# A change to a kernel

A Trainium2 kernel in raw Bass. Each change is traced through the code before it is run; then its result is given, and at the end why.

## The inputs

From the reference program:

~~~python
D_MODEL = 1024
BATCH = 1
SEQ = 256
DEPTH = 1
PLE_DIM = 256
EPS = 1e-6
GLA_HEADS = 4
GLA_DK = D_MODEL // 2 // GLA_HEADS
GLA_DV = D_MODEL // GLA_HEADS
GLA_RANK = 16
GLA_TAU = 16.0
GLA_CHUNK = 64
GLA_QK_W = GLA_HEADS * GLA_DK
GLA_V_W = GLA_HEADS * GLA_DV
ATT_GROUPS = ((128, 1), (512, 4), (2048, 16))
ATT_HEADS_PER_GROUP = 4
ATT_HEAD_DIM = 128
N_ATT_GROUPS = len(ATT_GROUPS)
N_ATT_HEADS = N_ATT_GROUPS * ATT_HEADS_PER_GROUP
ATT_W = ATT_HEADS_PER_GROUP * ATT_HEAD_DIM
ATT_BLOCK = 128
REL_BUCKETS = 32
REL_MAX_DIST = 2048
D_FF = 4 * D_MODEL
NEG_INF = -1e30
SPLIT_SIZES = (GLA_QK_W, GLA_QK_W, GLA_V_W, GLA_V_W, GLA_RANK,
               N_ATT_GROUPS * 3 * ATT_W, 2 * D_MODEL)
IN_COLS = sum(SPLIT_SIZES)
DEPTH_2 = 2
CHUNK = 64
N_MIXERS = 2
N_CONV_LAYERS = (DEPTH_2 + 1) // 2
N_MLA_LAYERS = DEPTH_2 // 2
D_FF_2 = 2816
FFN_RES_WEIGHT = 0.5
CONV_WIDTH = 31
N_HEADS = 8
QK_NOPE = 128
QK_ROPE = 64
V_HEAD = 128
Q_LORA = 512
KV_LORA = 256
Q_BLOCK = 128
def setup_inputs(seed=0):
    out = dict(first_inputs(seed))
    for name, value in second_inputs(seed + 1).items():
        if name != "x":
            out[name + "_2"] = value
    return out
def setup_inputs(seed=0):
    import zlib
    import numpy as np
    out = dict(_drawn_inputs(seed))
    spreads = {}
    factors = {'ln1': 3.483,
     'b_a': 3.555,
     'gla_gn': 7.559,
     'ln2': 3.054,
     'ln3': 54.508,
     'ffn_norm1_2': 5.117,
     'mix_norm_2': 4.343,
     'ffn_norm2_2': 5.973,
     'conv_norm_2': 4.15,
     'mla_q_norm_2': 8.0,
     'mla_kv_norm_2': 8.0,
     'final_norm_2': 8.084}
    for name, (base, spread) in spreads.items():
        noise = np.random.default_rng([zlib.crc32(name.encode()), seed]).standard_normal(out[name].shape)
        drawn = base * np.exp(spread * noise) if base else spread * noise
        out[name] = __import__('jax').numpy.asarray(drawn.astype(out[name].dtype))
    for name, factor in factors.items():
        out[name] = (out[name] * factor).astype(out[name].dtype)
    return out
~~~

## The kernel

This version passes the check below. Parts that the changes do not touch are left out, as marked.

~~~python
from contextlib import ExitStack
import numpy as np
import concourse.bass as bass
from concourse import mybir
F32 = mybir.dt.float32
F32R = mybir.dt.float32r
I32 = mybir.dt.int32
ACT = mybir.ActivationFunctionType
ALU = mybir.AluOpType
AX_X = mybir.AxisListType.X
P = 128
D = 1024
T = 256
NT = T // P
NC = D // P
EPS = 1e-6
# ... lines 17 to 23 stand in the diff
ATT_GROUPS = ((128, 1), (512, 4), (2048, 16))
ATT_G, ATT_H, HD = 3, 4, 128
# ... lines 26 to 29 left out
CONV_W = 31
MLA_H, NOPE, ROPE, VH, Q_LORA, KV_LORA = 8, 128, 64, 128, 512, 256
# ... lines 32 to 40 left out
GAIN_AT, _n = {}, 0
for _name, _c in GAINS:
    GAIN_AT[_name] = _n
# ... lines 44 to 73 left out
    def __init__(self, name, src, groups, kns, moving, evac, layout="F", width=W, loop=None):
        self.name, self.src, self.groups, self.kns = name, src, groups, kns
        self.moving, self.evac, self.layout, self.width, self.loop = moving, evac, layout, width, loop
# ... lines 77 to 81 left out
        first, per, turns = self.loop
# ... lines 83 to 85 left out
    def block(self, g, j):
        return self.block0 + g * len(self.kns) + j
def program(nc, a, out):
    with ExitStack() as ctx:
        def sb(name, shape, dt=F32):
            return ctx.enter_context(nc.sbuf_tensor(name, shape, dt))
        def sem(name):
            return ctx.enter_context(nc.semaphore(name))
        guard = nc.sbuf_tensor("plain", [P, 64, T], F32)
        plain = guard.__enter__()
        guard.__exit__(None, None, None)
        parts = sb("parts", [P, 32, 2, T], F32R)
# ... lines 98 to 102 left out
        val = sb("val", [P, 2, T])
        t1 = sb("t1", [P, 2, T])
        work = sb("work", [P, 5, T])
        t2, gated = work[:, 0:2, :], work[:, 2:4, :]
# ... lines 107 to 109 left out
        rstd = sb("rstd", [P, T])
# ... lines 111 to 113 left out
        ident = sb("ident", [P, P])
        ones = sb("ones", [P, P])
        tri = sb("tri", [P, P])
        flip = sb("flip", [P, P])
        gain = sb("gain", [P, GAIN_N])
        taps = sb("taps", [P, NC, CONV_W])
# ... lines 120 to 122 left out
        consts = sb("consts", [P, 2])
        blast = sb("blast", [P, 16])
        sbias = sb("sbias", [P, 2, ATT_G, T])
        logit = sb("logit", [P, 9 * P])
# ... lines 127 to 133 stand in the diff
        onehot = probT[0:REL_BUCKETS + 1, :]
        posi = t1[:, 1, :].bitcast(I32)
        bias_dram = nc.dram_tensor("bias_rows", (ATT_G, ATT_H, BIAS_N), F32, kind="Internal").ap()
# ... lines 137 to 142 stand in the diff
            return plain[:, u:u + n, :].rearrange("p a b -> p (a b)")
        def bcast(ap, n):
# ... lines 145 to 148 left out
        def cols(ap, at=0, width=W):
            v = rows(ap)
            return lambda g, k, n: [(0, width, v[:, k:k + n, bass.ds(g * width + at, width)])]
# ... lines 152 to 162 left out
        K8 = [4, 4]
        K22 = [3, 3, 3, 3, 3, 3, 2, 2]
        K32 = [4] * 8
        def from_xa(k):
            return xa[:, k, :, :]
        def from_parts(c):
            return lambda k: parts[:, c + k, :, :]
        phases = []
        def add(*args, **kw):
            phases.append(Phase(*args, **kw))
        add("ha", wide(w_in, COL_HA, P), 1, K8, from_xa, ("ha",), width=P)
        add("gla_q", cols(w_in, 0), 2, K8, from_xa, ("keep", 0))
# ... lines 175 to 190 stand in the diff
        def ffn(w, i, nxt):
            add(f"{w}_up{i}", pair_cols(a[f"{w}_w1_2"][i], a[f"{w}_w3_2"][i]), 2 * FF2 // W, K8, from_xa,
# ... lines 193 to 196 left out
        pw1 = a["conv_w_pw1_2"][0]
# ... lines 198 to 214 left out
        by = {p.name: p for p in phases}
# ... lines 216 to 235 left out
        after = {"w_out": "mlp1", "mlp2": "w_pg", "pw2": "ffn2_up0", "ffn1_down0": "pw1", "ffn2_down0": "ffn1_up1",
                 "ffn1_down1": "mla_a", "w_o": "ffn2_up1"}
        norms, pairs, sums = {}, {}, 0
# ... lines 239 to 244 left out
        pair_of = {"w_out": "mlp1", "mlp2": "w_pg", "w_pp": "ln_f", "ffn1_down0": "pw1", "pw2": "ffn2_up0",
                   "ffn2_down0": "ffn1_up1", "ffn1_down1": "mla_a", "w_o": "ffn2_up1", "ffn2_down1": "final"}
        norm_at = {"gla_q": "w_in", "mlp1": "mlp1", "w_pg": "w_pg", "ffn1_up0": "ffn1_up0", "pw1": "pw1",
# ... lines 248 to 253 stand in the diff
        s_p = sem("s_p")
        s_rel = sem("s_rel")
# ... lines 256 to 266 left out
        new_x = sem("new_x")
# ... lines 268 to 272 left out
        kept = sem("kept")
# ... lines 274 to 277 left out
        s_pe = sem("s_pe")
        s_dv = sem("s_dv")
        s_ac = sem("s_ac")
        order = {"pe": {}, "dv": {}, "ac": {}}
# ... lines 282 to 302 stand in the diff
            e.wait_ge(s_dv, order["dv"][n])
        def ac_did(e, n):
            e.wait_ge(s_ac, order["ac"][n])
        def locate(s):
            return blocks[s]
        block = ctx.enter_context(nc.Block())
        @block.sync
        def _(sp):
            at = 0
            for name, n in GAINS:
                v = a[name]
                v = v if len(v.shape) == 1 else v.rearrange("a n -> (a n)")
                sp.dma_start(gain_rows[at:at + n, :], v.rearrange("(c p) -> c p", p=P)).then_inc(s_rows, 16)
# ... lines 316 to 356 left out
        def _(pe):
# ... lines 358 to 401 left out
            def transpose_to(dst, src, n=P):
                return nc.tensor.transpose(dst, src, ident[0:n, 0:n])
# ... lines 404 to 426 left out
            def gla_step(k):
# ... lines 428 to 468 left out
                if k == 4:
# ... lines 470 to 483 left out
                    last.then_inc(s_pe, 1)
                if k == 5:
                    dv_did(pe, "osq")
                    for h in range(GLA_H):
                        for vh in range(2):
# ... lines 489 to 548 stand in the diff
                        with pe.Fori(0, turns) as i:
                            for g in groups:
                                product_group(p, g, i, len(groups), False)
                        continue
                    for g in groups:
                        product_group(p, g, None, 0, g == 0)
                        if g == 0 and p.name in norm_at:
# ... lines 556 to 566 stand in the diff
                                for t in range(NT):
                                    last = transpose_to(misc[:, 0, k * T + t * P:k * T + (t + 1) * P],
                                                        plain[:, 40 + t, k * P:(k + 1) * P])
# ... lines 570 to 579 stand in the diff
                    norm_sum_step("ckv", token=True)
                if p.name == "ukv_v":
                    pe.wait_ge(kept, by["ukv_v"].kept0 + 4)
                    for n in range(2):
                        for c in range(2):
                            last = mm(misc[:, n, c * T:(c + 1) * T], ropec[:, 1:1 + P], plain[:, 28 + 2 * n + c, :],
# ... lines 586 to 594 stand in the diff
                for t in range(NT):
                    n = k * NT + t
                    last = transpose_to(misc_flat[:, t * D + k * P:t * D + (k + 1) * P],
                                        plain[:, 8 + k, t * P:(t + 1) * P])
            last.then_inc(s_pe, 1)
        @block.scalar
        def _(act):
            act_fn = nc.scalar.activation
            mine = [0]
            def step(ins):
                mine[0] += 1
                ins.then_inc(actq, 1)
                act.wait_ge(actq, mine[0])
            sides = [0]
            def settle():
                sides[0] += 1
                act.wait_ge(s_ac, sides[0])
            def round_block(p, g, j, s0, i):
                slot, kn = s0 % RING, p.kns[j]
                act.wait_ge(raw_landed[s0 % RAW], lin(landed[s0], 16 * RING // RAW, i))
                if s0 >= RING:
                    act.wait_ge(used, lin(s0 - RING + 1, RING, i))
# ... lines 617 to 628 stand in the diff
                nch = p.width // P
                act.wait_ge(used, lin(p.block(g, len(p.kns) - 1) + 1, RING if i is not None else 0, i))
                if G >= 2:
                    act.wait_ge(val_done, lin(G - 1, per, i))
                nc.scalar.copy(lohalf[:, G % 2, 0:nch, :], ps[:, G % 2, 0:nch, T:2 * T]).then_inc(lohalf_done, 1)
            def square_pair(name, c, src):
                q = pairs[name][0] + c
                act.wait_ge(new_x, q + 1)
                if q >= 2:
                    act.wait_ge(summed, q - 1)
                act_fn(sq[:, q % 2, :, :], src, ACT.Square).then_inc(squared, 1)
# ... lines 640 to 665 left out
            def gla_step(k):
# ... lines 667 to 671 left out
                if k == 1:
                    dv_did(act, "b")
                    act_fn(flat(40, 4), flat(36, 4), ACT.Exp)
                    act_fn(flat(44, 4), flat(36, 4), ACT.Exp, scale=-1.0).then_inc(s_ac, 1)
# ... lines 676 to 678 left out
                    act_fn(flat(48, 4), flat(48, 4), ACT.Exp).then_inc(s_ac, 1)
                    settle()
                if k == 2:
                    pe_did(act, "koutT")
                    dv_did(act, "gla_in")
                    nc.scalar.copy(flat(40, 4), misc_flat[:, 1024:2048]).then_inc(s_ac, 1)
                    settle()
                if k == 4:
                    pe_did(act, "o")
                    nc.scalar.copy(flat(24, 8), misc_flat[:, :]).then_inc(s_ac, 1)
# ... lines 689 to 709 stand in the diff
                square_pair("w_in", c, x[:, 2 * c:2 * c + 2, :])
            dv_did(act, "trig")
            act_fn(sin[:, :], root[:, :], ACT.Sin, scale=0.5)
            act_fn(cos[:, :], rstd[:, :], ACT.Sin, scale=-0.5, bias=consts[:, 1:2]).then_inc(s_ac, 1)
            settle()
            for p in phases:
                for groups, turns in p.segments():
# ... lines 717 to 723 left out
                    for g in groups:
                        for j in range(len(p.kns)):
# ... lines 726 to 738 stand in the diff
                    for c in range(4):
                        square_pair("ffn1_up0", c, x[:, 2 * c:2 * c + 2, :])
                if p.name == "pw1":
# ... lines 742 to 745 left out
                    act_fn(units(10, 8), units(10, 8), ACT.Silu).then_inc(s_ac, 1)
                    settle()
                if p.name == "mla_kr":
# ... lines 749 to 756 stand in the diff
            vec = nc.vector
            TT, TS, STT = vec.tensor_tensor, vec.tensor_scalar, vec.scalar_tensor_tensor
            mine = [0]
            loop = [None, 0]
            def step(ins):
                mine[0] += 1
                ins.then_inc(dve, 1)
                v.wait_ge(dve, lin(mine[0], loop[1], loop[0]))
            def done(name, ins):
                ins.then_inc(s_dv, 1)
                v.wait_ge(s_dv, order["dv"][name])
            def keep(p, g, ins):
                ins.then_inc(kept, 1)
                v.wait_ge(kept, p.kept0 + g + 1)
            def rest_block(p, g, j, s0, i):
                slot, kn = s0 % RING, p.kns[j]
                v.wait_ge(hi_done, lin(s0 + 1, RING, i))
# ... lines 774 to 785 stand in the diff
                    ins = TS(dst[:, c, 0, :], src[:, c, :], gain[:, at + c:at + c + 1], None, ALU.mult)
# ... lines 787 to 790 left out
            def split(dst, src, n):
                step(vec.tensor_copy(dst[:, :, 0, :], src))
                TT(dst[:, :, 1, :], src, dst[:, :, 0, :].bitcast(F32), ALU.subtract).then_inc(ready, n)
            def norm_step(name, dst=rstd, token=False):
# ... lines 795 to 797 left out
                vec.reciprocal(dst[:, :], root[:, :]).then_inc(norm_read, 1)
# ... lines 799 to 805 left out
            def evacuate(p, g, i, per):
# ... lines 807 to 816 left out
                if kind == "keep_sq":
                    name, c = ("cq" if g < 2 else "ckv"), g % 2
                    TT(units(2 * g, 2), val[:, :, :], r2, ALU.mult).then_inc(new_x, 1)
                    v.wait_ge(new_x, pairs[name][0] + c + 1)
                if kind == "keep_tok":
                    for t in range(NT):
                        ins = TS(plain[:, p.evac[1] + 2 * g + t, :], val[:, t, :], rstd_tok[:, t:t + 1], None, ALU.mult)
                    keep(p, g, ins)
                if kind == "func":
# ... lines 826 to 828 left out
                    TT(t1[:, :, :], val[:, :, :], r2, ALU.mult).then_inc(gate_in, 1)
                    v.wait_ge(gate_in, n + 1)
                if kind in ("swiglu", "glu") and g % 2 == 0:
                    n = p.gate0 + g // 2
                    v.wait_ge(gate_out, lin(n, per // 2, i))
                    TT(t1[:, :, :], val[:, :, :], r2, ALU.mult).then_inc(gate_in, 1)
# ... lines 835 to 851 stand in the diff
                    u = p.evac[1] + 2 * g
                    step(TT(units(u, 2), val[:, :, :], units(u, 2), ALU.mult))
                if kind == "mix":
# ... lines 855 to 863 stand in the diff
                        split_gained(xa[:, 2 * g:2 * g + 2, :, :], xs, p.evac[2] + 2 * g, 2)
                if kind == "ple":
                    v.wait_ge(gate_out, by["w_pg"].gate0 + 4)
                    xs = x[:, 2 * g:2 * g + 2, :]
# ... lines 868 to 874 stand in the diff
                    pe_did(v, "z")
# ... lines 876 to 897 left out
                if k == 3:
# ... lines 899 to 901 left out
                    for n in (1, 2):
                        pe_did(v, f"upd{n}")
                        for h in range(GLA_H):
                            at = (n % 2) * 1024 + h * GLA_DV
                            ins = STT(plain[:, 52 + n * 4 + h, :], plain[:, 48 + n * 4 + h, :],
# ... lines 907 to 909 left out
                if k == 4:
                    ac_did(v, "o")
                    done("osq", TT(flat(32, 8), flat(24, 8), flat(24, 8), ALU.mult))
# ... lines 913 to 920 stand in the diff
                        at = GAIN_AT["gla_gn"] + c
# ... lines 922 to 939 stand in the diff
            pe_did(v, "tapsT")
            done("taps", vec.tensor_copy(taps[:, :, :], ps[:, 0, 1, 0:256].rearrange("p (c j) -> p c j", c=NC)
                                         [:, :, 0:CONV_W]))
# ... lines 943 to 946 left out
            for c in range(4):
                pe_did(v, f"xT{c}")
                vec.tensor_copy(x[:, 2 * c:2 * c + 2, :], misc[:, c, :].rearrange("p (k t) -> p k t", k=2)
                                ).then_inc(new_x, 1)
                v.wait_ge(new_x, c + 1)
                split_gained(xa[:, 2 * c:2 * c + 2, :, :], x[:, 2 * c:2 * c + 2, :], GAIN_AT["ln1"] + 2 * c, 2)
# ... lines 953 to 959 stand in the diff
            step(vec.tensor_copy(ang, posi))
# ... lines 961 to 970 left out
            step(TS(cos[:, :], ang, -2.0, 1.0, ALU.mult, ALU.add))
# ... lines 972 to 986 stand in the diff
                                for j in range(len(p.kns)):
# ... lines 988 to 993 left out
                    for g in groups:
# ... lines 995 to 998 left out
                        if p.name == "w_pg" and g == 2:
                            pe_did(v, "pT")
# ... lines 1001 to 1014 stand in the diff
                    for c in range(4):
                        xs = x[:, 2 * c:2 * c + 2, :]
                        step(TT(t2[:, :, :], xs, bcast(rstd[:, :], 2), ALU.mult))
                        at = GAIN_AT["ln_f"] + 2 * c
                        TS(x[:, 2 * c, :], t2[:, 0, :], gain[:, at:at + 1], None, ALU.mult)
                        TS(x[:, 2 * c + 1, :], t2[:, 1, :], gain[:, at + 1:at + 2], None, ALU.mult
                           ).then_inc(new_x, 1)
                        v.wait_ge(new_x, pairs["ffn1_up0"][0] + c + 1)
# ... lines 1023 to 1040 stand in the diff
                        at = GAIN_AT["conv_norm_2"] + c
                        ins = STT(plain[:, 10 + c, :], plain[:, 10 + c, :], gain[:, at:at + 1], rstd[:, :],
# ... lines 1043 to 1049 left out
                    done("cqn", vec.tensor_copy(stat[:, 6:7], consts[:, 0:1]))
                    norm_step("ckv", rstd2, token=True)
                    split_gained(parts[:, 8:10, :, :], units(4, 2), GAIN_AT["mla_kv_norm_2"], 2)
                    done("ckvn", vec.tensor_copy(stat[:, 6:7], consts[:, 0:1]))
                if p.name == "ukv_v":
                    for n in range(2):
# ... lines 1056 to 1060 left out
                        ins = TT(q, q, t1[:, :, :], ALU.add)
# ... lines 1062 to 1065 left out
                    step(TT(t1[:, 0, :], misc[:, 2, 0:T], sin[:, :], ALU.mult))
                    step(TT(plain[:, 6, :], plain[:, 6, :], cos[:, :], ALU.mult))
# ... lines 1068 to 1075 stand in the diff
                at = GAIN_AT["final_norm_2"] + c
                ins = STT(plain[:, 8 + c, :], x[:, c, :], gain[:, at:at + 1], rstd[:, :], ALU.mult, ALU.mult)
# ... lines 1078 to 1081 left out
        def _(pl):
            gp = nc.gpsimd
            mine = [0]
            def step(ins):
                mine[0] += 1
                ins.then_inc(pool, 1)
                pl.wait_ge(pool, mine[0])
# ... lines 1089 to 1158 left out
~~~

## The check

Each version is built for the chip and then run in the instruction-level simulator with its race detector on. The run must end, and the outputs must be finite and agree with the reference within bounds. A version can fail by a data race, a semaphore race, a deadlock, NaN or inf, wrong values, a read of memory that it has not written, or a refusal by the build. The simulator fills memory that was never written with NaN and refuses most reads of bytes that still belong to an earlier tile. The race detector takes semaphore waits and drains, with what follows from them, as order. Queue order serves between TensorE's matmuls and transposes, except in the row-tile case below; on another engine it does not order a compute instruction's write after an earlier compute instruction's read, whatever the distance. It also counts as data races, when nothing orders them, two engines on one PSUM bank and 32-partition quadrant, reads included; two matmuls from different row tiles of one tiling mode into one bank and quadrant; and two Pool instructions in which different Q7 cores both read or both write the same 16 partitions, the cores being counted from each operand's start partition. A wait on an engine's compute instruction covers its earlier compute instructions. Most reads of SBUF or PSUM bytes last written under another tensor's name are refused, padding included.

## Change 1, to the kernel above

~~~diff
--- before.py
+++ after.py
@@ -17,7 +17,8 @@
 W = 256
 RAW = 4
 RING = 8
-AHEAD = 5
+ROUND_AHEAD = 7
+REST_AHEAD = 5
 PLE = 256
 GLA_H, GLA_DK, GLA_DV, GLA_RANK, GLA_CHUNK = 4, 128, 256, 16, 64
 GLA_QK, GLA_V = GLA_H * GLA_DK, GLA_H * GLA_DV
@@ -127,7 +128,7 @@
         probT = work[:, :, :].rearrange("p a b -> p (a b)")[:, 0:9 * P]
         wa2 = sbias[0:GLA_RANK + 1, 1, 0:2, :].rearrange("p a b -> p (a b)")
         ha = sbias[0:32, 1, 2, :]
-        stat = sb("stat", [P, 8])
+        stat = sb("stat", [P, 16])
         gain_rows = logit[0:GAIN_N, 0:P]
         dw_rows = logit[0:CONV_W, P:P + D]
         relrow = t1[0:REL_BUCKETS + 1, 0, 0:ATT_G * ATT_H]
@@ -137,6 +138,12 @@
         ps = ctx.enter_context(nc.psum_tensor("ps", [P, 2, 2, 512], F32))
         misc = ctx.enter_context(nc.psum_tensor("misc", [P, 4, 512], F32))
         misc_flat = misc[:, :, :].rearrange("p a b -> p (a b)")
+        def diag(c, j):
+            n = (c - 5) * CONV_W + j
+            if n < 9:
+                return logit[:, n * P:(n + 1) * P]
+            n -= 9
+            return plain[:, 18 + n // 2, (n % 2) * P:(n % 2 + 1) * P]
         def units(u, n=1):
             return plain[:, u:u + n, :]
         def flat(u, n=1):
@@ -175,16 +182,17 @@
         add("gla_k", cols(w_in, GLA_QK), 2, K8, from_xa, ("keep", 4))
         add("gla_v", cols(w_in, 2 * GLA_QK), 4, K8, from_xa, ("keep_tok", 8), layout="T")
         add("hr", cols(w_in, 2 * GLA_QK + GLA_V), 4, K8, from_xa, ("func", ACT.Silu, 16))
-        for g in range(ATT_G):
+        for g in (2, 0, 1):
             at, u = COL_ATT + g * 3 * ATT_W, 24 + 12 * g
             add(f"att_q{g}", cols(w_in, at), 2, K8, from_xa, ("keep", u, float(HD) ** -0.5))
             add(f"att_k{g}", cols(w_in, at + ATT_W), 2, K8, from_xa, ("keep", u + 4))
             add(f"att_v{g}", cols(w_in, at + 2 * ATT_W), 2, K8, from_xa, ("keep_tok", u + 8), layout="T")
         add("gates", cols(w_in, COL_GATE), 8, K8, from_xa, ("func", ACT.Sigmoid, 0))
-        add("y_gla", cols(a["w_o_gla"][0]), 4, K8, from_parts(12), ("times", 0))
-        add("y_att", cols(a["w_o_attn"][0]), 4, [4], from_parts(20), ("mix", 0, 8, 24))
-        add("w_out", cols(a["w_out"][0]), 4, K8, from_parts(24), ("resid", 1.0, GAIN_AT["ln2"]))
-        add("mlp1", cols(a["w_mlp1"][0]), 16, K8, from_xa, ("relu2",), loop=(1, 4, 3))
+        add("y_gla", cols(a["w_o_gla"][0]), 4, K8, lambda k: parts[:, (12 if k < 4 else 14) + k, :, :], ("times", 0))
+        add("y_att", cols(a["w_o_attn"][0]), 4, [4], from_parts(24), ("mix", 0, 8))
+        add("w_out", cols(a["w_out"][0]), 4, K8, lambda k: parts[:, (8 if k < 4 else 24) + k, :, :],
+            ("resid", 1.0, GAIN_AT["ln2"]))
+        add("mlp1", cols(a["w_mlp1"][0]), 16, K8, from_xa, ("relu2",), loop=(4, 4, 2))
         add("mlp2", cols(a["w_mlp2"][0]), 4, K32, from_parts(0), ("resid", 1.0, GAIN_AT["ln3"]))
         add("w_pg", cols(a["w_pg"][0]), 4, K8, from_xa, ("func", ACT.Sigmoid, 0))
         add("w_pp", cols(a["w_pp"][0]), 4, [2], from_parts(16), ("ple", 0))
@@ -248,6 +256,19 @@
                    "ffn2_up0": "ffn2_up0", "ffn1_up1": "ffn1_up1", "mla_a": "mla_a", "ffn2_up1": "ffn2_up1",
                    "ha": "w_in"}
         del norm_at["gla_q"]
+        upad = flat(0, 9)[:, 0:NC * (T + CONV_W - 1)].rearrange("p (c t) -> p c t", c=NC)
+        def softmax_places(ng, par):
+            n, at = ng * P, par * 3 * P
+            return (logit[:, at:at + n], logit[:, at + n:at + 3 * n], probT[:, at:at + n],
+                    probT[:, at + n:at + 3 * n], stat[:, 8 * par:8 * par + 6])
+        def logit_banks(ng, par):
+            if ng == 1:
+                return misc[:, par, 0:P], misc[:, par, P:3 * P]
+            return misc[:, 0, 0:ng * P], misc_flat[:, 512:512 + 2 * ng * P]
+        def probT_banks(ng, par):
+            if ng == 1:
+                return misc[:, 2 + par, 0:P], misc[:, 2 + par, P:3 * P]
+            return logit_banks(ng, par)
         s_rows = sem("s_rows")
         s_setup = sem("s_setup")
         s_x = sem("s_x")
@@ -282,21 +303,29 @@
         def name_steps(engine, names):
             for n in names:
                 order[engine][n] = len(order[engine]) + 1
-        heads = [f"att{h}" for h in range(ATT_H)]
-        mheads = [f"mla{h}" for h in range(MLA_H)]
+        def one_ahead(first, others):
+            names = [f"mla0.{first}"]
+            for h in range(MLA_H):
+                names += [f"mla{h + 1}.{first}"] if h + 1 < MLA_H else []
+                names += [f"mla{h}.{s}" for s in others]
+            return names
         name_steps("pe", ["gainT", "tapsT", "rel"] + [f"xT{c}" for c in range(4)]
-                   + ["z", "cum", "scores", "koutT", "upd0", "upd1", "upd2", "o", "osum"]
-                   + [f"{h}.{s}" for h in heads for s in ("qk", "pT", "pv")]
-                   + ["pT"] + ["rope_q0", "rope_q1", "rope_k"]
-                   + [f"{h}.{s}" for h in mheads for s in ("qk", "pT", "pv")] + ["outT"])
+                   + ["z", "cum", "scores", "koutT", "upd0", "upd1", "upd2", "o", "osum", "att0.qk"]
+                   + [n for h in range(3) for n in (f"att{h}.pT", f"att{h}.pv", f"att{h + 1}.qk")]
+                   + ["att3.pT", "att3.pv", "pT", "conv5", "conv6", "conv7", "rope_q0", "rope_q1", "rope_k"]
+                   + one_ahead("qk", ("pT", "pv")) + ["outT"])
+        mla_dv = ["mla0.max"]
+        for h in range(MLA_H):
+            mla_dv += [f"mla{h + 1}.max"] if h + 1 < MLA_H else []
+            mla_dv += [f"mla{h}.norm"] + ([f"mla{h - 1}.o"] if h else [])
         name_steps("dv", ["gain", "taps", "rel", "trig", "setup", "z", "abs", "log", "b", "blast", "gla_in", "attn"]
                    + ["st0", "st1", "st2", "osq", "og"]
-                   + [f"{h}.{s}" for h in heads for s in ("max", "norm", "o")]
-                   + ["ple_free", "lnf", "conv", "convn", "cqn", "ckvn", "rope_q", "rope_k"]
-                   + [f"{h}.{s}" for h in mheads for s in ("max", "norm", "o")] + ["final", "out"])
+                   + [f"att{h}.{s}" for h in range(ATT_H) for s in ("max", "norm", "o")]
+                   + ["ple_free", "lnf", "glu", "conv", "convn", "cqn", "ckvn", "rope_q", "rope_k"]
+                   + mla_dv + ["mla7.o", "final", "out"])
         name_steps("ac", ["trig", "log", "expb", "expd", "ktok", "o", "oroot"]
-                   + [f"{h}.{s}" for h in heads for s in ("exp", "pT")]
-                   + ["conv"] + [f"{h}.{s}" for h in mheads for s in ("exp", "pT")])
+                   + [f"att{h}.{s}" for h in range(ATT_H) for s in ("exp", "pT")]
+                   + ["diag5", "diag6", "diag7", "conv"] + one_ahead("exp", ("pT",)))
         def pe_did(e, n):
             e.wait_ge(s_pe, order["pe"][n])
         def dv_did(e, n):
@@ -489,60 +518,61 @@
                             last = mm(misc_flat[:, h * T:(h + 1) * T], ones[:, :], plain[:, 32 + 2 * h + vh, :],
                                       start=(vh == 0), stop=(vh == 1), skip_group_check=True)
                     last.then_inc(s_pe, 1)
-            def attend(name, step, ng, qk, value, bias):
+            def attend(name, step, ng, qk, value, bias, masked=0, par=0):
+                l0, l1, p0, p1, _ = softmax_places(ng, par)
                 if step == "qk":
+                    o0, o1 = logit_banks(ng, par)
                     for g in range(ng):
-                        for t, o in ((0, misc[:, 0, g * P:(g + 1) * P]),
-                                     (1, misc[:, 1 + g // 2, (g % 2) * T:(g % 2) * T + T])):
+                        for t, o in ((0, o0[:, g * P:(g + 1) * P]), (1, o1[:, g * T:(g + 1) * T])):
                             terms = qk(g)
                             for n, (q, k) in enumerate(terms):
                                 mm(o, q[:, t * P:(t + 1) * P], k[:, 0:(t + 1) * P], start=(n == 0), stop=False,
                                    skip_group_check=True)
-                            last = mm(o, flip[:, :], bias[:, g, (1 - t) * P:T], start=False, stop=True,
+                            m = masked * t
+                            last = mm(o[:, m:], flip[:, :], bias[:, g, (1 - t) * P + m:T], start=False, stop=True,
                                       skip_group_check=True)
                     last.then_inc(s_pe, 1)
                 if step == "pT":
                     dv_did(pe, f"{name}.norm")
-                    for n in range(3 * ng):
-                        o = misc[:, 0, n * P:(n + 1) * P] if n < ng else misc_flat[:, 512 + (n - ng) * P:
-                                                                                   512 + (n - ng + 1) * P]
-                        last = transpose_to(o, logit[:, n * P:(n + 1) * P])
+                    o0, o1 = probT_banks(ng, par)
+                    for o, l, tiles in ((o0, l0, ng), (o1, l1, 2 * ng)):
+                        for n in range(tiles):
+                            last = transpose_to(o[:, n * P:(n + 1) * P], l[:, n * P:(n + 1) * P])
                     last.then_inc(s_pe, 1)
                 if step == "pv":
                     ac_did(pe, f"{name}.pT")
-                    o = misc[:, 3, 0:T]
+                    o = misc[:, 3, 0:T] if ng > 1 else ps[:, 0, par, 0:T]
                     for g in range(ng):
-                        mm(o[:, 0:P], value(g, 0), probT[:, g * P:(g + 1) * P], start=(g == 0), stop=False,
+                        mm(o[:, 0:P], value(g, 0), p0[:, g * P:(g + 1) * P], start=(g == 0), stop=False,
                            skip_group_check=True)
                     for g in range(ng):
                         for t in range(NT):
-                            n = ng + 2 * g + t
-                            last = mm(o[:, P:T], value(g, t), probT[:, n * P:(n + 1) * P],
+                            n = 2 * g + t
+                            last = mm(o[:, P:T], value(g, t), p1[:, n * P:(n + 1) * P],
                                       start=False, stop=(g == ng - 1 and t == 1), skip_group_check=True)
                     last.then_inc(s_pe, 1)
             def att_head(h, step):
                 if step == "qk":
                     pe.wait_ge(s_bias[h % 2], 16 * (h // 2 + 1))
                     if h == 0:
-                        pe.wait_ge(kept, by["att_v2"].kept0 + 2)
+                        pe.wait_ge(kept, by["att_v1"].kept0 + 2)
                         dv_did(pe, "og")
-                    else:
-                        dv_did(pe, f"att{h - 1}.o")
+                if step == "pv" and h:
+                    dv_did(pe, f"att{h - 1}.o")
                 attend(f"att{h}", step, ATT_G, lambda g: [(plain[:, 24 + 12 * g + h, :], plain[:, 28 + 12 * g + h, :])],
                        lambda g, t: plain[:, 32 + 12 * g + 2 * (h // 2) + t, (h % 2) * P:(h % 2) * P + P],
                        sbias[:, h % 2, :, :])
             def mla_head(h, step):
-                if step == "qk":
-                    if h == 0:
-                        dv_did(pe, "rope_k")
-                    else:
-                        dv_did(pe, f"mla{h - 1}.o")
+                if step == "qk" and h == 0:
+                    dv_did(pe, "rope_k")
+                if step == "pv" and h >= 2:
+                    dv_did(pe, f"mla{h - 2}.o")
                 r = (h % 2) * ROPE
                 attend(f"mla{h}", step, 1,
                        lambda g: [(plain[:, 20 + h, :], plain[:, 32 + h, :]),
                                   (plain[r:r + ROPE, 28 + h // 2, :], plain[r:r + ROPE, 6, :])],
                        lambda g, t: plain[:, 40 + 2 * (h // 2) + t, (h % 2) * P:(h % 2) * P + P],
-                       sbias[:, 0, 0:1, :])
+                       sbias[:, 0, 0:1, :], P, h % 2)
             for p in phases:
                 for groups, turns in p.segments():
                     if turns is not None:
@@ -556,11 +586,10 @@
                             norm_sum_step(norm_at[p.name], token=p.name == "ha")
                         if p.name == "hr":
                             gla_step(g)
-                        if p.name == "gates" and g % 2 == 0:
-                            att_head(g // 2, "qk")
-                        if p.name == "gates" and g % 2 == 1:
-                            att_head(g // 2, "pT")
-                            att_head(g // 2, "pv")
+                        if (p.name == "gates" and g % 2 == 0 and g) or (p.name == "y_gla" and g == 0):
+                            att_head(g // 2 - 1 if g else 3, "pv")
+                        if p.name == "gates":
+                            att_head(g // 2, "pT" if g % 2 else "qk")
                         if p.name == "w_pg" and g == 2:
                             pe.wait_ge(s_p, 16)
                             for k in range(2):
@@ -570,10 +599,18 @@
                             last.then_inc(s_pe, 1)
                 if p.name == "hr":
                     gla_step(4)
+                if p.name == "att_q2":
                     gla_step(5)
                 if p.name == "w_pp":
                     norm_sum_step("ln_f")
                 if p.name == "pw1":
+                    dv_did(pe, "glu")
+                    for c in range(5, NC):
+                        ac_did(pe, f"diag{c}")
+                        for j in range(CONV_W):
+                            last = mm(misc_flat[:, (c - 5) * T:(c - 4) * T], diag(c, j), upad[:, c, j:j + T],
+                                      start=(j == 0), stop=(j == CONV_W - 1), skip_group_check=True)
+                        last.then_inc(s_pe, 1)
                     norm_sum_step("conv")
                 if p.name == "mla_kr":
                     norm_sum_step("cq")
@@ -586,9 +623,12 @@
                                       start=(c == 0), stop=(c == 1), skip_group_check=True)
                         last.then_inc(s_pe, 1)
                     mm(misc[:, 2, 0:T], ropec[:, 1:1 + P], plain[:, 6, :], start=True, stop=True).then_inc(s_pe, 1)
+                    mla_head(0, "qk")
                     for h in range(MLA_H):
-                        for step in ("qk", "pT", "pv"):
-                            mla_head(h, step)
+                        if h + 1 < MLA_H:
+                            mla_head(h + 1, "qk")
+                        mla_head(h, "pT")
+                        mla_head(h, "pv")
             norm_sum_step("final")
             dv_did(pe, "final")
             for k in range(NC):
@@ -617,12 +657,12 @@
                 nc.scalar.copy(wsplit[:, slot, 0:kn, 0, 0:p.width], raw[:, s0 % RAW, 0:kn, 0:p.width]
                                ).then_inc(hi_done, 1)
             def ahead(p, g, j, i):
-                s = p.block(g, j) + AHEAD
+                s = p.block(g, j) + ROUND_AHEAD
                 if i is None:
                     if s < len(blocks):
                         round_block(*locate(s), s, None)
                 else:
-                    o = g * len(p.kns) + j + AHEAD
+                    o = g * len(p.kns) + j + ROUND_AHEAD
                     round_block(p, o // len(p.kns), o % len(p.kns), s, i)
             def take_lohalf(p, g, i, per):
                 G = p.group0 + g
@@ -689,21 +729,24 @@
                     settle()
                 if k == 5:
                     pe_did(act, "osum")
-                    act_fn(flat(48, 4), misc_flat[:, 0:1024], ACT.Sqrt, bias=consts[:, 0:1], scale=1.0 / GLA_DV
+                    act_fn(flat(44, 4), misc_flat[:, 0:1024], ACT.Sqrt, bias=consts[:, 0:1], scale=1.0 / GLA_DV
                            ).then_inc(s_ac, 1)
                     settle()
-            def attend(name, ng):
-                n0 = ng * P
-                dv_did(act, f"{name}.max")
-                act_fn(logit[:, 0:n0], misc[:, 0, 0:n0], ACT.Exp, bias=stat[:, 2:3], accum_out=stat[:, 4:5])
-                act_fn(logit[:, n0:3 * n0], misc_flat[:, 512:512 + 2 * n0], ACT.Exp, bias=stat[:, 3:4],
-                       accum_out=stat[:, 5:6]).then_inc(s_ac, 1)
-                settle()
-                pe_did(act, f"{name}.pT")
-                nc.scalar.copy(probT[:, 0:n0], misc[:, 0, 0:n0])
-                nc.scalar.copy(probT[:, n0:3 * n0], misc_flat[:, 512:512 + 2 * n0]).then_inc(s_ac, 1)
-                settle()
-            for s in range(AHEAD):
+            def attend(name, ng, what, par=0):
+                l0, l1, p0, p1, st = softmax_places(ng, par)
+                if what == "exp":
+                    dv_did(act, f"{name}.max")
+                    o0, o1 = logit_banks(ng, par)
+                    act_fn(l0, o0, ACT.Exp, bias=st[:, 2:3], accum_out=st[:, 4:5])
+                    act_fn(l1, o1, ACT.Exp, bias=st[:, 3:4], accum_out=st[:, 5:6]).then_inc(s_ac, 1)
+                    settle()
+                if what == "pT":
+                    pe_did(act, f"{name}.pT")
+                    o0, o1 = probT_banks(ng, par)
+                    nc.scalar.copy(p0, o0)
+                    nc.scalar.copy(p1, o1).then_inc(s_ac, 1)
+                    settle()
+            for s in range(ROUND_AHEAD):
                 round_block(*locate(s), s, None)
             act.wait_ge(const_ready, 1)
             for c in range(4):
@@ -726,13 +769,22 @@
                             ahead(p, g, j, None)
                         if g == 0 and p.name in norm_at:
                             norm_step(norm_at[p.name], token=p.name == "ha")
+                        if p.name == "gates" and g % 2 == 1:
+                            attend(f"att{g // 2}", ATT_G, "exp")
+                        if (p.name == "gates" and g % 2 == 0 and g) or (p.name == "y_gla" and g == 0):
+                            attend(f"att{g // 2 - 1 if g else 3}", ATT_G, "pT")
                         evacuate(p, g, None, 0)
                         if p.name == "hr":
                             gla_step(g)
-                        if p.name == "gates" and g % 2 == 1:
-                            attend(f"att{g // 2}", ATT_G)
+                        if p.name == "pw1" and g in (1, 3, 5):
+                            c = 5 + g // 2
+                            for j in range(CONV_W):
+                                last = act_fn(diag(c, j), ident[:, :], ACT.Copy, scale=taps[:, c, j:j + 1])
+                            last.then_inc(s_ac, 1)
+                            settle()
                 if p.name == "hr":
                     gla_step(4)
+                if p.name == "att_q2":
                     gla_step(5)
                 if p.name == "w_pp":
                     norm_step("ln_f")
@@ -749,8 +801,11 @@
                     norm_step("cq", Q_LORA)
                     norm_step("ckv", KV_LORA, token=True)
                 if p.name == "ukv_v":
+                    attend("mla0", 1, "exp", 0)
                     for h in range(MLA_H):
-                        attend(f"mla{h}", 1)
+                        if h + 1 < MLA_H:
+                            attend(f"mla{h + 1}", 1, "exp", (h + 1) % 2)
+                        attend(f"mla{h}", 1, "pT", h % 2)
             norm_step("final")
         @block.vector
         def _(v):
@@ -774,12 +829,12 @@
                 TT(wsplit[:, slot, 0:kn, 1, 0:p.width], raw[:, s0 % RAW, 0:kn, 0:p.width],
                    wsplit[:, slot, 0:kn, 0, 0:p.width].bitcast(F32), ALU.subtract).then_inc(lo_done, 1)
             def ahead(p, g, j, i):
-                s = p.block(g, j) + AHEAD
+                s = p.block(g, j) + REST_AHEAD
                 if i is None:
                     if s < len(blocks):
                         rest_block(*locate(s), s, None)
                 else:
-                    o = g * len(p.kns) + j + AHEAD
+                    o = g * len(p.kns) + j + REST_AHEAD
                     rest_block(p, o // len(p.kns), o % len(p.kns), s, i)
             def split_gained(dst, src, at, n):
                 for c in range(n):
@@ -835,17 +890,17 @@
                     v.wait_ge(gate_in, lin(n + 1, per // 2, i))
                 if kind in ("swiglu", "glu") and g % 2 == 1:
                     n, c = p.gate0 + g // 2, lin(g - 1, per, i)
-                    step(TT(t2[:, :, :], val[:, :, :], r2, ALU.mult))
+                    if kind == "glu":
+                        step(TT(t2[:, :, :], val[:, :, :], r2, ALU.mult))
                     v.wait_ge(gate_out, lin(n + 1, per // 2, i))
                     if kind == "glu":
                         step(TT(upad[:, g - 1:g + 1, CONV_W - 1:], t2[:, :, :], gated[:, :, :], ALU.mult))
                     else:
-                        step(TT(t2[:, :, :], t2[:, :, :], gated[:, :, :], ALU.mult))
+                        step(TT(t2[:, :, :], val[:, :, :], gated[:, :, :], ALU.mult))
                         split(parts[:, bass.ds(c, 2), :, :], t2[:, :, :], 2)
                 if kind == "relu2":
                     c = lin(2 * g, 2 * per, i)
-                    step(STT(t1[:, :, :], val[:, :, :], 0.0, r2, ALU.max, ALU.mult))
-                    step(TT(t2[:, :, :], t1[:, :, :], t1[:, :, :], ALU.mult))
+                    step(STT(t2[:, :, :], val[:, :, :], 0.0, val[:, :, :], ALU.max, ALU.mult))
                     split(parts[:, bass.ds(c, 2), :, :], t2[:, :, :], 2)
                 if kind == "times":
                     v.wait_ge(gate_out, by["gates"].gate0 + 8)
@@ -855,9 +910,14 @@
                     u, w = p.evac[1] + 2 * g, p.evac[2] + 2 * g
                     step(TT(t2[:, :, :], val[:, :, :], units(w, 2), ALU.mult))
                     step(TT(t2[:, :, :], t2[:, :, :], units(u, 2), ALU.add))
-                    split(parts[:, p.evac[3] + 2 * g:p.evac[3] + 2 * g + 2, :, :], t2[:, :, :], 2)
+                    c = (8 if g < 2 else 24) + 2 * g
+                    split(parts[:, c:c + 2, :, :], t2[:, :, :], 2)
                 if kind == "resid":
                     xs = x[:, 2 * g:2 * g + 2, :]
+                    if p.name == "mlp2" or "_down" in p.name:
+                        if g == 0 and p.name == "mlp2":
+                            step(TT(rstd[:, :], rstd[:, :], rstd[:, :], ALU.mult))
+                        step(TT(val[:, :, :], val[:, :, :], r2, ALU.mult))
                     STT(xs, val[:, :, :], p.evac[1], xs, ALU.mult, ALU.add).then_inc(new_x, 1)
                     v.wait_ge(new_x, pairs[pair_of[p.name]][0] + g + 1)
                     if p.evac[2] is not None:
@@ -868,7 +928,6 @@
                     step(TT(t2[:, :, :], val[:, :, :], units(2 * g, 2), ALU.mult))
                     TT(xs, xs, t2[:, :, :], ALU.add).then_inc(new_x, 1)
                     v.wait_ge(new_x, pairs[pair_of[p.name]][0] + g + 1)
-            upad = flat(0, 9)[:, 0:NC * (T + CONV_W - 1)].rearrange("p (c t) -> p c t", c=NC)
             def gla_step(k):
                 b3 = flat(36, 4).rearrange("p (h c t) -> p h c t", h=GLA_H, c=4)
                 if k == 0:
@@ -913,8 +972,8 @@
                 if k == 5:
                     v.wait_ge(gate_out, by["hr"].gate0 + 4)
                     ac_did(v, "oroot")
-                    step(vec.reciprocal(flat(48, 4), flat(48, 4)))
-                    rg = plain[:, 48:52, :].unsqueeze(2).to_broadcast([P, 4, 2, T])
+                    step(vec.reciprocal(flat(44, 4), flat(44, 4)))
+                    rg = plain[:, 44:48, :].unsqueeze(2).to_broadcast([P, 4, 2, T])
                     o4 = flat(24, 8).rearrange("p (h v t) -> p h v t", h=4, v=2)
                     step(TT(o4, o4, rg, ALU.mult))
                     for c in range(NC):
@@ -922,18 +981,22 @@
                         ins = STT(units(16 + c)[:, 0, :], units(24 + c)[:, 0, :], gain[:, at:at + 1],
                                   units(16 + c)[:, 0, :], ALU.mult, ALU.mult)
                     done("og", ins)
-            def attend(name, ng, dst):
-                n0 = ng * P
-                pe_did(v, f"{name}.qk")
-                vec.tensor_reduce(stat[:, 0:1], misc[:, 0, 0:n0], AX_X, ALU.max)
-                step(vec.tensor_reduce(stat[:, 1:2], misc_flat[:, 512:512 + 2 * n0], AX_X, ALU.max))
-                done(f"{name}.max", TS(stat[:, 2:4], stat[:, 0:2], -1.0, None, ALU.mult))
-                ac_did(v, f"{name}.exp")
-                step(vec.reciprocal(stat[:, 0:2], stat[:, 4:6]))
-                TS(logit[:, 0:n0], logit[:, 0:n0], stat[:, 0:1], None, ALU.mult)
-                done(f"{name}.norm", TS(logit[:, n0:3 * n0], logit[:, n0:3 * n0], stat[:, 1:2], None, ALU.mult))
-                pe_did(v, f"{name}.pv")
-                done(f"{name}.o", vec.tensor_copy(dst, misc[:, 3, 0:T]))
+            def attend(name, ng, what, dst=None, par=0):
+                l0, l1, _, _, st = softmax_places(ng, par)
+                if what == "max":
+                    pe_did(v, f"{name}.qk")
+                    o0, o1 = logit_banks(ng, par)
+                    vec.tensor_reduce(st[:, 0:1], o0, AX_X, ALU.max)
+                    step(vec.tensor_reduce(st[:, 1:2], o1, AX_X, ALU.max))
+                    done(f"{name}.max", TS(st[:, 2:4], st[:, 0:2], -1.0, None, ALU.mult))
+                if what == "norm":
+                    ac_did(v, f"{name}.exp")
+                    step(vec.reciprocal(st[:, 0:2], st[:, 4:6]))
+                    TS(l0, l0, st[:, 0:1], None, ALU.mult)
+                    done(f"{name}.norm", TS(l1, l1, st[:, 1:2], None, ALU.mult))
+                if what == "o":
+                    pe_did(v, f"{name}.pv")
+                    done(f"{name}.o", vec.tensor_copy(dst, misc[:, 3, 0:T] if ng > 1 else ps[:, 0, par, 0:T]))
             v.wait_ge(const_ready, 1)
             pe_did(v, "gainT")
             done("gain", vec.tensor_copy(gain[:, :], ps[:, 0, 0, 0:GAIN_N]))
@@ -953,7 +1016,7 @@
                 if c == 0:
                     for s in range(3):
                         rest_block(*locate(s), s, None)
-            for s in range(3, AHEAD):
+            for s in range(3, REST_AHEAD):
                 rest_block(*locate(s), s, None)
             ang, turn = val[:, 0, :], val[:, 1, :]
             v.wait_ge(s_setup, 16 * 6)
@@ -972,15 +1035,15 @@
             done("setup", vec.tensor_copy(sin[:, :], turn))
             for p in phases:
                 if p.name == "y_gla":
-                    split(parts[:, 12:20, :, :], units(16, 8), 8)
-                    split(parts[:, 20:24, :, :], units(60, 4), 4)
+                    split(parts[:, 12:16, :, :], units(16, 4), 4)
+                    split(parts[:, 18:22, :, :], units(20, 4), 4)
                 if p.name == "pw1":
                     v.wait_ge(used, p.block0)
                     step(vec.memset(upad[:, :, 0:CONV_W - 1], 0.0))
                 for groups, turns in p.segments():
                     if turns is not None:
                         base = mine[0]
-                        per_turn = {"relu2": 3 * 4, "swiglu": 3 * 2}[p.evac[0]]
+                        per_turn = {"relu2": 2 * 4, "swiglu": 2 * 2}[p.evac[0]]
                         with v.Fori(0, turns) as i:
                             loop[:] = [i, per_turn]
                             for g in groups:
@@ -1001,14 +1064,20 @@
                             done("ple_free", vec.tensor_copy(units(44, 2), misc[:, 0, :].rearrange(
                                 "p (k t) -> p k t", k=2)))
                             split(parts[:, 16:18, :, :], units(44, 2), 2)
+                        if p.name == "gates" and g % 2 == 1:
+                            attend(f"att{g // 2}", ATT_G, "max")
+                            attend(f"att{g // 2}", ATT_G, "norm")
                         evacuate(p, g, None, 0)
                         if p.name == "hr":
                             gla_step(g)
-                        if p.name == "gates" and g % 2 == 1:
-                            h = g // 2
-                            attend(f"att{h}", ATT_G, plain[:, 60 + h, :])
+                        if (p.name == "gates" and g % 2 == 0 and g) or (p.name == "y_gla" and g == 0):
+                            h = g // 2 - 1 if g else 3
+                            attend(f"att{h}", ATT_G, "o", plain[:, 60 + h, :])
+                            if h == 3:
+                                split(parts[:, 24:28, :, :], units(60, 4), 4)
                 if p.name == "hr":
                     gla_step(4)
+                if p.name == "att_q2":
                     gla_step(5)
                 if p.name == "w_pp":
                     norm_step("ln_f")
@@ -1023,18 +1092,28 @@
                         split_gained(xa[:, 2 * c:2 * c + 2, :, :], xs, GAIN_AT["ffn_norm1_2"] + 2 * c, 2)
                     done("lnf", vec.tensor_copy(stat[:, 6:7], consts[:, 0:1]))
                 if p.name == "pw1":
-                    for c in range(NC):
-                        o = plain[:, 10 + c, :]
-                        step(TS(o, upad[:, c, 0:T], taps[:, c, 0:1], None, ALU.mult))
-                        for j in range(1, CONV_W):
-                            ins = STT(o, upad[:, c, j:j + T], taps[:, c, j:j + 1], o, ALU.mult, ALU.add)
-                            if j < CONV_W - 1:
-                                step(ins)
-                        if c % 2:
-                            ins.then_inc(new_x, 1)
-                            v.wait_ge(new_x, pairs["conv"][0] + c // 2 + 1)
-                        else:
-                            step(ins)
+                    done("glu", vec.tensor_copy(stat[:, 6:7], consts[:, 0:1]))
+                    for some in ((0, 1, 2), (3, 4)):
+                        for j in range(CONV_W):
+                            for c in some:
+                                o = plain[:, 10 + c, :]
+                                if j:
+                                    v.wait_ge(dve, mine[0] - len(some) + 1)
+                                    ins = STT(o, upad[:, c, j:j + T], taps[:, c, j:j + 1], o, ALU.mult, ALU.add)
+                                else:
+                                    ins = TS(o, upad[:, c, 0:T], taps[:, c, 0:1], None, ALU.mult)
+                                mine[0] += 1
+                                ins.then_inc(dve, 1)
+                        v.wait_ge(dve, mine[0])
+                        if some[0] == 0:
+                            vec.tensor_copy(stat[:, 8:9], consts[:, 0:1]).then_inc(new_x, 1)
+                    pe_did(v, "conv5")
+                    vec.tensor_copy(plain[:, 15, :], misc[:, 0, 0:T]).then_inc(new_x, 1)
+                    pe_did(v, "conv7")
+                    vec.tensor_copy(units(16, 2), misc_flat[:, T:3 * T].rearrange("p (c t) -> p c t", c=2)
+                                    ).then_inc(new_x, 1)
+                    vec.tensor_copy(stat[:, 9:10], consts[:, 0:1]).then_inc(new_x, 1)
+                    v.wait_ge(new_x, pairs["conv"][0] + 4)
                     done("conv", vec.tensor_copy(stat[:, 6:7], consts[:, 0:1]))
                     norm_step("conv")
                     for c in range(NC):
@@ -1068,8 +1147,14 @@
                     step(vec.memset(sbias[:, 0, 0, :], 0.0))
                     step(vec.memset(sbias[P - MLA_CHUNK:P, 0, 0, P + MLA_CHUNK:T], NEG))
                     done("rope_k", TT(plain[:, 6, :], plain[:, 6, :], t1[:, 0, :], ALU.add))
+                    attend("mla0", 1, "max")
                     for h in range(MLA_H):
-                        attend(f"mla{h}", 1, plain[:, 48 + h, :])
+                        if h + 1 < MLA_H:
+                            attend(f"mla{h + 1}", 1, "max", par=(h + 1) % 2)
+                        attend(f"mla{h}", 1, "norm", par=h % 2)
+                        if h:
+                            attend(f"mla{h - 1}", 1, "o", plain[:, 47 + h, :], (h - 1) % 2)
+                    attend("mla7", 1, "o", plain[:, 55, :], 1)
                     split(parts[:, 0:8, :, :], units(48, 8), 8)
             norm_step("final")
             for c in range(NC):
~~~

### Trace

1. Hunks in order.
- `AHEAD` splits into `ROUND_AHEAD = 7` (ScalarE) and `REST_AHEAD = 5` (VectorE); slots `raw` (RAW 4), `wsplit` (RING 8).
- `stat` grows to 16 columns.
- `diag(c, j)` names 93 tiles in `logit` and `plain` 18 onward.
- Attention groups run 2, 0, 1; `parts` indices of `y_gla`, `y_att`, `w_out` move; `mlp1` loop becomes (4, 4, 2).
- `upad` moves up; `softmax_places`, `logit_banks`, `probT_banks` are new.
- Step names for `s_pe`, `s_dv`, `s_ac` are reordered.
- PE `attend`: banks by `par`, `masked`, MLA `pv` into `ps[:, 0, par]`; the `.o` waits move from `qk` to `pv`.
- PE schedule: `pv` one group later, `gla_step(5)` after `att_q2`, conv 5 to 7 into `misc`, MLA `qk` one ahead.
- ScalarE: lookahead, `oroot` into units 44 to 47, split `attend`, `diag` writes.
- VectorE: lookahead, `rstd` scaling moved from `swiglu`/`relu2` to `resid`, `mix` split, units 44, split `attend`, new splits, `per_turn`, conv, MLA order.

2. Lookahead. Rounding block s+7 waits `used >= s0 - RING + 1` = s, the block before the current one. PE needs only blocks VectorE finished at s+5, so no cycle. The `raw` reload wait is among the lines left out. The `mlp1` loop covers groups 4 to 11 and reaches block offset 23+7 = 30 < 32, inside the phase. `per_turn`: `relu2` has one STT step plus one in `split`, 2*4; `swiglu` likewise 2*2. Both agree.

3. Step counts. PE in `gates`: g0 `att0.qk`, g1 `att0.pT`, g2 `att0.pv`, `att1.qk`; `att3.pT` at g7, `att3.pv` at `y_gla` g0. This matches the names. VectorE gives max, norm at odd g and `o` at the next even g; ScalarE gives exp, then pT. `glu`, `conv5..7` and `diag5..7` are each incremented once, in the named place. MLA lists match the three loops, ending `mla7.norm`, `mla6.o`, `mla7.o`.

4. Does `att{h+1}.qk` still follow the readers of banks 0 to 2 without its old wait? The `pv` just before it does `ac_did(pe, "att{h}.pT")`, which covers ScalarE's copies; VectorE's reduces precede `.norm`, waited at `pT`. `pv` into bank 3 waits `att{h-1}.o`. `probT` lies in `work`, shared with `t2` and `gated`; ScalarE writes it at `y_gla` g0, where `times` touches neither, and `mix` comes after VectorE's `pe_did("att3.pv")`.

5. `gla_step(5)` after `att_q2`. `att_q2` writes units 48 to 51, `att_k2` 52 to 55. The states 52 onward were read by PE step 4, which VectorE follows through `ac_did(v, "o")`. `oroot` uses 44 to 47, later written by `att_v1` on VectorE after `done("og")`. `att_q0` overwrites 24 onward also after `og`; `att_v0` overwrites the squares after `oroot`, which follows `osum`. Closed.

6. `parts`. `y_gla` reads 12 to 15 and 14+k = 18 to 21, as split. `y_att` reads 24 to 27. `mix` writes 8 to 11 for g 0, 1 and 28 to 31 for g 2, 3; `w_out` reads 8+k and 24+k = 28 to 31. Does `ready` arrive in time? VectorE splits 24:28 after `evacuate(y_gla, 0)` and `att3.pv`; PE issues that `pv` after group 0, and `y_gla` consumes only the first 8 counts. The count order 8, 4, 8 is kept.

7. Deferred scaling. relu(v·r)² = r²·relu(v)·v, and `mlp2` squares `rstd` at g0. For `swiglu` the second factor r moves past the down product, per token along the free dimension. `rstd` is rewritten only at g0 of the next normed phase. With `ln3` at 54.5 the unscaled values stay far inside fp32. The in-place `val` write precedes the final `v.wait_ge(new_x, ...)`.

8. `diag` placement. c=5: n 0 to 8 in `logit`, then units 18 to 28; c=7, j=30: n=92, minus 9 = 83, unit 59, within 64. No overlap with `upad` (0 to 8) or conv outputs (10 to 17). `logit` was last read by PE `att3.pT`, which ScalarE waited on. Operands are fp32 SBUF; `scale` is a `[128,1]` pointer.

9. Conv banks. `misc_flat[:, (c - 5) * T:(c - 4) * T]` gives c=5 columns 0:256, c=6 columns 256:512, c=7 columns 512:768. A bank holds 512 fp32, so conv5 and conv6 share bank 0 and conv7 is in bank 1. `start` on conv6 clears only bits of a finished group, so sums are right.

10. Who reads bank 0 meanwhile? VectorE runs `pe_did(v, "conv5")` then `vec.tensor_copy(plain[:, 15, :], misc[:, 0, 0:T])`. That wait covers the last conv5 matmul and earlier ones, not conv6's 31 matmuls. PE between conv5 and conv6 runs only `ac_did(pe, "diag6")`, signalled back at `pw1` g3, which says nothing about this copy. VectorE's earlier waits are on its own `dve` and `kept`-style counters and on `pw1` groups, all before conv5. `pe_did(v, "conv7")` comes after the copy. The Trainium skill, PSUM page, states that two engines on one bank and quadrant collide even at disjoint columns. Both accesses span 128 partitions. The five VectorE convolutions may delay the copy in time, but no semaphore orders the pair: a bank conflict.

11. A second pair there: `norm_sum_step("conv")` follows on PE; its target and waits are left out.

12. MLA banks. `qk` h goes to bank `par`, columns 0:128 and 128:384; `pT` to bank 2+par. `mla{h+1}.qk` follows `pv(h-1)`, whose `ac_did` covers `exp(h-1)` in the same bank. `pT(h)` follows `pv(h-2)`, covering that copy. `pv(h)` waits `mla{h-2}.o`. `exp(h+1)` writes `logit` after ScalarE's `pe_did("mla{h-1}.pT")`. With `masked`, t=1 adds bias columns 128:256 to `o[:, 128:]`, shapes equal; columns 0:128 were zero from the memset. Inside `ps` bank `par`, `start` at g0 clears bits and later columns overwrite. The prior use of `ps[:, 0]` is covered by `kept` on the last `ukv_v` group only as far as the left-out lines show.

13. Weighing. Counts, placements and algebra close. Steps before `pw1` show no fault in the printed lines. The conv5 copy against conv6's writes in bank 0 of `misc` is unordered on every schedule, so the forecast is a data race reported at that PSUM bank.

Verdict before the run: it fails with a data race (chance of passing: 7 in 100).

### Result

The version failed with a data race.

~~~text
PsumBankConflict: PSUM bank conflict (core 0): DVE READ(misc) and the earlier PE WRITE(misc) both use PSUM bank 4, partitions 0-31, and nothing orders them: the earlier instruction is PE instruction #4364 and engine DVE is only synchronized with PE instructions through #4333.
Prior Instruction I-5735 :  PE Matmult out=[dt.float32@misc_set+256:[[2048, 128], [1, 256]]] in=[dt.float32@plain_set+1746:[[16384, 128], [1, 256]], dt.float32@plain_set+11264:[[16384, 128], [1, 128]]] start_tensor_calc=False stop_tensor_calc=True tile_size=(128, 128) tile_position=(0, 0)  update:S[s_pe]++1
Current Instruction I-13459 : DVE TensorCopy wait:S[s_pe]>=30 out=[dt.float32@plain_set+3840:[[16384, 128], [1, 256]]] in=[dt.float32@misc_set:[[2048, 128], [1, 256]]]  update:S[new_x]++1
~~~

## Trying a fix

Step 10 found this fault. PE instruction #4364, stop=True, updating s_pe, is conv6's last matmul at misc+256; the DVE copy waits only for s_pe>=30, conv5, hence #4333, exactly 31 matmuls earlier. Both use bank 4, the first bank of misc, so the copy must wait for conv6.

~~~diff
--- before.py
+++ after.py
@@ -1108,5 +1108,5 @@
                         if some[0] == 0:
                             vec.tensor_copy(stat[:, 8:9], consts[:, 0:1]).then_inc(new_x, 1)
-                    pe_did(v, "conv5")
+                    pe_did(v, "conv6")
                     vec.tensor_copy(plain[:, 15, :], misc[:, 0, 0:T]).then_inc(new_x, 1)
                     pe_did(v, "conv7")
~~~

Waiting for conv6 puts all writes of the first misc bank before the copy; conv7 writes only the next bank, and the second copy already waits for conv7. No count changes, and conv6 needs only diag6 and the glu mark, both earlier, so no cycle arises. The main risk is norm_sum_step("conv"), whose left-out bank might meet these copies, then the reordered MLA heads, which had not all been checked when the run stopped. Chance of passing: 77 in 100.

The patched version passed the check.

The pass confirms that ordering the first convolution copy after `conv6` clears the reported pair; the patched version was not run on a chip. It is a cure that keeps all three TensorE convolutions and gives up only the overlap of that copy with `conv6`, which the rule on banks forbids while both use one bank. Another place to mend is the matmul output, with each convolution channel in its own bank of `misc` and the copies reading from there; whether those banks are free beside `norm_sum_step("conv")` rests on left-out lines. The risk named for `norm_sum_step("conv")` rested on left-out lines, and no report came there.

## Why change 1 failed

The deciding rule is in the check and in the Trainium skill, PSUM page: two engines on one bank and quadrant need an order, even at disjoint columns. Before the change VectorE made all eight channels in SBUF, so no convolution touched PSUM. On a chip an overlap raises a collision error and can corrupt the read, by that page; whether the copy would meet `conv6` there was not run.

The trace in hindsight. Steps 9 and 10 decided it. In step 10, "signalled back at `pw1` g3" holds for ScalarE's `c = 5 + g // 2`. Its list of VectorE's earlier waits omits `gate_out`, on which the printed `glu` branch also waits; that wait precedes `done("glu", ...)` and so conv5, and the conclusion stands. Step 7 is false in saying that `rstd` is rewritten only at g0: `norm_step("ln_f")`, `norm_step("conv")`, `norm_step("cq")` and `norm_step("final")` rewrite it after a phase, though none falls between an up product and its down product. Step 5 is incomplete about the squares in units 32 to 39: `att_v0` overwrites only 32 to 35, and `att_q1` overwrites 36 to 39, also after `og`, so its conclusion stands. Step 7 also cites the wrong gain: `ln3` scales the input of `w_pg`, while `mlp1` takes `ln2`. Step 4's "where `times` touches neither" leans on `val` and `units` only and stands. Steps 2, 11 and 12 rested in part on left-out lines. The patched version changes only one awaited name, and in it the `raw` reload, `norm_sum_step("conv")` and MLA's reuse of `ps[:, 0]` raised no report in the simulator.

To carry over. When matmul groups are packed through a flat PSUM view, divide each column range by 512 fp32 to find its bank. A reader on another engine needs an order against every group that writes that bank and quadrant: it waits for the group, or the group waits for it. A group placed in another bank needs no order against that reader on this account.
